# A change to a kernel

A Trainium2 kernel in Tile for eight cores. Each change is traced through the code before it is run; then its result is given, and at the end why.

## The reference

~~~python
import math
import jax, jax.numpy as jnp
from jax import lax
import numpy as np
D_MODEL = 1024
BATCH = 1
SEQ = 512
DEPTH = 1
CHUNK = 64
SSD_DIM = D_MODEL
SSD_HEAD_DIM = 64
SSD_HEADS = SSD_DIM // SSD_HEAD_DIM
SSD_NGROUPS = 2
SSD_STATE = 128
SSD_CONV = 4
POOL_DIM = D_MODEL
POOL_WINDOWS = (2, 4, 8, 16)
POOL_GROUPS = len(POOL_WINDOWS)
POOL_GROUP_DIM = POOL_DIM // POOL_GROUPS
MIX_DIM = SSD_DIM + POOL_DIM
CONV_DIM = SSD_DIM + 2 * SSD_NGROUPS * SSD_STATE
IN_DIM = SSD_DIM + CONV_DIM + SSD_HEADS + POOL_DIM
D_FF = 2816
NORM_EPS = 1e-6
kernel_name = "hybrid_ssd_pool_macaron_block"
def rms_norm(x, g):
    xf = x.astype(jnp.float32)
    y = xf * lax.rsqrt(jnp.mean(xf * xf, axis=-1, keepdims=True) + NORM_EPS)
    return (y * g.astype(jnp.float32)).astype(x.dtype)
def swiglu(h, w_gate, w_up, w_down):
    return (jax.nn.silu(h @ w_gate) * (h @ w_up)) @ w_down
def causal_depthwise_conv(u, w, b):
    c = u.shape[-1]
    y = lax.conv_general_dilated(
        u, w.astype(u.dtype)[:, None, :], window_strides=(1,),
        padding=[(SSD_CONV - 1, 0)], dimension_numbers=('NWC', 'WIO', 'NWC'),
        feature_group_count=c)
    return y + b.astype(u.dtype)
def ssd_chunked_scan(xh, dt, A, Bh, Ch):
    b, s, h, p = xh.shape
    n = Bh.shape[-1]
    c = s // CHUNK
    X = (xh * dt[..., None]).reshape(b, c, CHUNK, h, p)
    Bc = Bh.reshape(b, c, CHUNK, h, n)
    Cc = Ch.reshape(b, c, CHUNK, h, n)
    A_cs = jnp.cumsum((dt * A).reshape(b, c, CHUNK, h).transpose(0, 3, 1, 2), axis=-1)
    causal = jnp.tril(jnp.ones((CHUNK, CHUNK), dtype=bool))
    L = jnp.exp(jnp.where(causal, A_cs[..., :, None] - A_cs[..., None, :], -jnp.inf))
    y_diag = jnp.einsum('bclhn,bcshn,bhcls,bcshp->bclhp', Cc, Bc, L, X)
    decay_states = jnp.exp(A_cs[..., -1:] - A_cs)
    states = jnp.einsum('bclhn,bhcl,bclhp->bchpn', Bc, decay_states, X)
    chunk_decay = jnp.exp(A_cs[..., -1])
    def step(carry, inp):
        st, dec = inp
        return dec[..., None, None] * carry + st, carry
    _, prev = lax.scan(step, jnp.zeros((b, h, p, n), jnp.float32),
                       (states.transpose(1, 0, 2, 3, 4), chunk_decay.transpose(2, 0, 1)))
    prev = prev.transpose(1, 0, 2, 3, 4)
    y_off = jnp.einsum('bclhn,bchpn,bhcl->bclhp', Cc, prev, jnp.exp(A_cs))
    return (y_diag + y_off).reshape(b, s, h, p)
def ssd_group(z, xbc, dt_raw, conv_w, conv_b, dt_bias, a_log, d_skip, ssd_norm):
    b, s, _ = z.shape
    xbc = jax.nn.silu(causal_depthwise_conv(xbc, conv_w, conv_b)).astype(jnp.float32)
    gn = SSD_NGROUPS * SSD_STATE
    xs = xbc[..., :SSD_DIM].reshape(b, s, SSD_HEADS, SSD_HEAD_DIM)
    rep = SSD_HEADS // SSD_NGROUPS
    Bh = jnp.repeat(xbc[..., SSD_DIM:SSD_DIM + gn].reshape(b, s, SSD_NGROUPS, SSD_STATE), rep, axis=2)
    Ch = jnp.repeat(xbc[..., SSD_DIM + gn:].reshape(b, s, SSD_NGROUPS, SSD_STATE), rep, axis=2)
    dt = jax.nn.softplus(dt_raw.astype(jnp.float32) + dt_bias.astype(jnp.float32))
    A = -jnp.exp(a_log.astype(jnp.float32))
    y = ssd_chunked_scan(xs, dt, A, Bh, Ch) + d_skip.astype(jnp.float32)[:, None] * xs
    yg = (y.reshape(b, s, SSD_DIM) * jax.nn.silu(z.astype(jnp.float32))).reshape(b, s, SSD_NGROUPS, -1)
    yg = yg * lax.rsqrt(jnp.mean(yg * yg, axis=-1, keepdims=True) + NORM_EPS)
    return (yg.reshape(b, s, SSD_DIM) * ssd_norm.astype(jnp.float32)).astype(z.dtype)
def multiscale_pool_group(u, pool_w, pool_scale):
    b, s, _ = u.shape
    uf = u.astype(jnp.float32).reshape(b, s, POOL_GROUPS, POOL_GROUP_DIM)
    csp = jnp.pad(jnp.cumsum(uf, axis=1), ((0, 0), (1, 0), (0, 0), (0, 0)))
    t = jnp.arange(s)
    outs = []
    for gi, win in enumerate(POOL_WINDOWS):
        cg = csp[:, :, gi]
        lo = jnp.pad(cg[:, :s + 1 - win], ((0, 0), (win - 1, 0), (0, 0)))
        cnt = jnp.minimum(t + 1, win).astype(jnp.float32)[None, :, None]
        outs.append((cg[:, 1:] - lo) / cnt - uf[:, :, gi])
    pooled = jnp.stack(outs, axis=2)
    y = jnp.einsum('bsgc,gcd->bsgd', pooled, pool_w.astype(jnp.float32)).reshape(b, s, POOL_DIM)
    return (y * pool_scale.astype(jnp.float32)).astype(u.dtype)
def setup_float32(seed: int = 0) -> dict:
    key = jax.random.key(0)
    ks = jax.random.split(key, 24)
    f32 = jnp.float32
    def nrm(k, shape, scale):
        return jax.random.normal(k, shape, f32) * scale
    def gain(k, shape):
        return 1.0 + 0.05 * jax.random.normal(k, shape, f32)
    L = DEPTH
    dt0 = jnp.exp(jax.random.uniform(ks[9], (L, SSD_HEADS), f32) * (math.log(0.1) - math.log(1e-3)) + math.log(1e-3))
    dt_bias = dt0 + jnp.log(-jnp.expm1(-dt0))
    return {
        "x": jax.random.normal(ks[0], (BATCH, SEQ, D_MODEL), f32),
        "ffn1_norm": gain(ks[1], (L, D_MODEL)),
        "ffn1_w_gate": nrm(ks[2], (L, D_MODEL, D_FF), D_MODEL ** -0.5),
        "ffn1_w_up": nrm(ks[3], (L, D_MODEL, D_FF), D_MODEL ** -0.5),
        "ffn1_w_down": nrm(ks[4], (L, D_FF, D_MODEL), D_FF ** -0.5),
        "mix_norm": gain(ks[5], (L, D_MODEL)),
        "w_in": nrm(ks[6], (L, D_MODEL, IN_DIM), D_MODEL ** -0.5),
        "conv_w": nrm(ks[7], (L, SSD_CONV, CONV_DIM), SSD_CONV ** -0.5),
        "conv_b": nrm(ks[8], (L, CONV_DIM), 0.02),
        "dt_bias": dt_bias,
        "a_log": jnp.log(jax.random.uniform(ks[10], (L, SSD_HEADS), f32, 1.0, 16.0)),
        "d_skip": gain(ks[11], (L, SSD_HEADS)),
        "ssd_norm": gain(ks[12], (L, SSD_DIM)),
        "pool_w": nrm(ks[13], (L, POOL_GROUPS, POOL_GROUP_DIM, POOL_GROUP_DIM), POOL_GROUP_DIM ** -0.5),
        "pool_scale": gain(ks[14], (L, POOL_DIM)),
        "w_out": nrm(ks[15], (L, MIX_DIM, D_MODEL), MIX_DIM ** -0.5),
        "ffn2_norm": gain(ks[16], (L, D_MODEL)),
        "ffn2_w_gate": nrm(ks[17], (L, D_MODEL, D_FF), D_MODEL ** -0.5),
        "ffn2_w_up": nrm(ks[18], (L, D_MODEL, D_FF), D_MODEL ** -0.5),
        "ffn2_w_down": nrm(ks[19], (L, D_FF, D_MODEL), D_FF ** -0.5),
        "final_norm": gain(ks[20], (D_MODEL,)),
    }
def reference_float32(x, ffn1_norm, ffn1_w_gate, ffn1_w_up, ffn1_w_down, mix_norm, w_in, conv_w, conv_b,
              dt_bias, a_log, d_skip, ssd_norm, pool_w, pool_scale, w_out, ffn2_norm,
              ffn2_w_gate, ffn2_w_up, ffn2_w_down, final_norm):
    for i in range(DEPTH):
        x = x + 0.5 * swiglu(rms_norm(x, ffn1_norm[i]), ffn1_w_gate[i], ffn1_w_up[i], ffn1_w_down[i])
        h = rms_norm(x, mix_norm[i])
        proj = h @ w_in[i]
        o1 = SSD_DIM
        o2 = o1 + CONV_DIM
        o3 = o2 + SSD_HEADS
        z, xbc, dt_raw, u = proj[..., :o1], proj[..., o1:o2], proj[..., o2:o3], proj[..., o3:]
        y_ssd = ssd_group(z, xbc, dt_raw, conv_w[i], conv_b[i], dt_bias[i], a_log[i], d_skip[i], ssd_norm[i])
        y_pool = multiscale_pool_group(u, pool_w[i], pool_scale[i])
        x = x + jnp.concatenate([y_ssd, y_pool], axis=-1) @ w_out[i]
        x = x + 0.5 * swiglu(rms_norm(x, ffn2_norm[i]), ffn2_w_gate[i], ffn2_w_up[i], ffn2_w_down[i])
    return rms_norm(x, final_norm)
_drawn_inputs = setup_float32
def setup_float32(seed=0):
    import zlib
    import numpy as np
    out = dict(_drawn_inputs(seed))
    spreads = {}
    factors = {'conv_b': 4.047, 'ffn2_norm': 3.817}
    for name, (base, spread) in spreads.items():
        noise = np.random.default_rng([zlib.crc32(name.encode()), seed]).standard_normal(out[name].shape)
        drawn = base * np.exp(spread * noise) if base else spread * noise
        out[name] = __import__('jax').numpy.asarray(drawn.astype(out[name].dtype))
    for name, factor in factors.items():
        out[name] = (out[name] * factor).astype(out[name].dtype)
    return out
def setup_inputs():
    return {k: jnp.asarray(v).astype(jnp.bfloat16) for k, v in setup_float32(0).items()}
def reference(**inputs):
    out = reference_float32(**{k: v.astype(jnp.float32) for k, v in inputs.items()})
    return jax.tree.map(lambda v: v.astype(jnp.bfloat16), out)
~~~

## The kernel

This version passes the check below. Parts that the changes do not touch are left out, as marked.

~~~python
import numpy as np
import ml_dtypes
import concourse.bass as bass
from concourse.masks import make_identity
from concourse import mybir
AF = mybir.ActivationFunctionType
ALU = mybir.AluOpType
AX = mybir.AxisListType
BF = mybir.dt.bfloat16
F32 = mybir.dt.float32
GROUPS = [list(range(8))]
NH = 2
S = 512
D = 1024
TH = S // NH
T = TH // 8
Q = 128 // T
DW = D // Q
KQ = DW // 128
NT = TH // 128
NB = TH // 64
FF = 352
FT = [(0, 128), (128, 128), (256, 96)]
EPS = 1e-6
# ... lines 25 to 41 left out
    pair = (p[:, None] % T) == (p[None, :] % T)
# ... lines 43 to 56 left out
def kernel(tc, ins, outs):
# ... lines 58 to 70 left out
    ):
        def W(shape, dt, name, tag=None):
            return wp.tile(shape, dt, name=name, tag=tag or name)
        def K(shape, dt, tag, bufs=2):
            return kp.tile(shape, dt, name=tag, tag=tag, bufs=bufs)
        def PM():
            return pm.tile([128, 512], F32, name="mm", tag="mm")
        def PS():
            return psm.tile([128, 512], F32, name="sm", tag="sm")
        def PX():
            return pxp.tile([128, 512], F32, name="px", tag="px")
        def PY():
            return pyp_.tile([128, 512], F32, name="py", tag="py")
        DATA = mybir.DependencyInfo(mybir.DependencyClass.Sync, mybir.DependencyReason.DATA)
# ... lines 85 to 87 left out
        dma = nc.sync.dma_start
        chain = []
        gate = [None]
        def cdma(depth=3, **kw):
            d = nc.sync.dma_start(**kw)
            if gate[0] is not None:
                tc.add_manual_dep(d.ins, gate[0].name, DATA, reason="pace loads")
            if len(chain) >= depth:
                tc.add_manual_dep(d.ins, chain[-depth].name, DATA, reason="pace loads")
            chain.append(d.ins)
            return d
        def kview(ap):
            return ap.rearrange("(k p) c -> p k c", p=128)
        xt = [W([128, D], BF, f"xt{i}") for i in range(4)]
        wg1 = W([128, 8, FF], BF, "wg1")
# ... lines 103 to 105 left out
        wgv = kview(ins["ffn1_w_gate"][0])
# ... lines 107 to 111 left out
        epsc = W([128, 1], F32, "epsc")
# ... lines 113 to 115 left out
        first_ = W([128, 1], F32, "first")
        nc.scalar.activation(first_[:], epsc[:], AF.Tanh)
        ones_bf = W([128, 128], BF, "ones_bf")
        nc.vector.memset(ones_bf[:], 1.0)
        def xload(i):
            h, il = divmod(i, NT)
            rows = x[h * TH:(h + 1) * TH, :].rearrange("(s i a) c -> i s a c", s=8, i=NT)
            dma(out=xt[i][:], in_=rows[il])
        prow_ = [0]
        def prows(ap, n, eng=nc.sync):
            eng.dma_start(out=prm[prow_[0]:prow_[0] + n, :], in_=ap)
            prow_[0] += n
        xload(0)
        xload(1)
        for k in (0, 4):
            dma(out=wg1[:, k:k + 4], in_=wgv[:, k:k + 4])
        for k in (0, 4):
            dma(out=wu1[:, k:k + 4], in_=wuv[:, k:k + 4])
        xload(2)
        xload(3)
        wd1 = W([128, 3, D], BF, "wd1")
        dma(out=wd1[:, 0:2, :], in_=ins["ffn1_w_down"][0][0:256, :].rearrange("(j p) d -> p j d", p=128))
        dma(out=wd1[0:96, 2, :], in_=ins["ffn1_w_down"][0][256:352, :])
        dma(out=rest[:], in_=c_rest[:, :])
        wiv = kview(ins["w_in"][0])
        offs = {"B": 2048 + grp * 128, "C": 2304 + grp * 128, "x": 1024 + pid * 128,
                "z": pid * 128, "u": 2576 + pid * 128}
        win = {nm: W([128, 8, 130 if nm == "u" else 128], BF, f"win{nm}") for nm in offs}
        def load_win(nm):
            cdma(out=win[nm][:, :, 0:128], in_=wiv[:, :, bass.ds(offs[nm], 128)])
        load_win("u")
        for nm, eng in (("mix_norm", nc.scalar), ("ffn2_norm", nc.scalar), ("ssd_norm", nc.sync),
                        ("pool_scale", nc.sync)):
# ... lines 149 to 167 left out
        wg2 = W([128, 8, FF], BF, "wg2", "wg1")
        wu2 = W([128, 8, FF], BF, "wu2", "wu1")
        wd2 = W([128, 3, D], BF, "wd2", "wd1")
        gf = W([128, DW], BF, "gf")
        def load_wo(*cs):
            for c in cs:
                for k in range(c * 2, c * 2 + 2):
                    cdma(out=wo[:, k, :], in_=wov[:, k, :])
        def loads1(after):
            gate[0] = after
            load_win("z")
# ... lines 179 to 181 left out
            load_wo(4, 5)
        def loads2(after):
            gate[0] = after
            load_wo(6, 7, 0, 1, 2, 3)
        def loads3(after):
            gate[0] = after
            wgv2 = kview(ins["ffn2_w_gate"][0])
# ... lines 189 to 199 left out
        onesf = W([128, 128], F32, "onesf")
# ... lines 201 to 208 left out
        pair = W([128, 128], F32, "pair")
# ... lines 210 to 218 left out
        for n, pn in enumerate(("dt_bias", "a_log")):
            nc.gpsimd.dma_start(out=hv[:, n, :], in_=ins[pn][0:1, :].to_broadcast([128, 2]))
        for hh in range(2):
            nc.gpsimd.dma_start(out=dsk[hh * 64:(hh + 1) * 64, :],
                                in_=ins["d_skip"][0:1, hh:hh + 1].to_broadcast([64, 1]))
        cv = W([128, 55], F32, "cv")
        def load_cols(src, n, c0):
            pt = PS()[:, 0:n]
            nc.tensor.matmul(pt, lhsT=src[:], rhs=ident[0:n, 0:n], start=True, stop=True)
            nc.vector.tensor_copy(cv[:, c0:c0 + n], pt)
        g1, gm, g3, gs, gp = (cv[:, 8 * n:8 * n + 8] for n in range(5))
        cwc = lambda n, k: cv[:, 40 + n * 4 + k:41 + n * 4 + k]
        cbc = lambda n: cv[:, 52 + n:53 + n]
        I32 = mybir.dt.int32
        epsr = W([128, 2 * T], F32, "epsr")
        nc.gpsimd.memset(epsr[:], 2048 * EPS / 128)
        mhalf = W([128, 2], F32, "mhalf")
        nc.gpsimd.memset(mhalf[:], -0.5)
        def rsqrt(x_, n=1, scale=1.0, eps=0.0):
            xs = K([128, n], F32, f"rq_x{n}", 3)
            y = K([128, n], F32, f"rq_y{n}", 4)
            (nc.gpsimd if eps else nc.vector).tensor_scalar(xs[:], x_, scale, eps, ALU.mult, ALU.add)
            nc.gpsimd.tensor_tensor(y[:], xs[:], mhalf[:, 0:n], ALU.pow)
            return y
        xT = [W([128, 8, TH], BF, f"xT{h}") for h in range(NH)]
        rcol = [W([128, NT], F32, f"rcol{h}") for h in range(NH)]
        rrow = [W([128, TH], F32, f"rrow{h}") for h in range(NH)]
        def s0t(i):
            h, il = divmod(i, NT)
            for hf in range(2):
                pt = (PM() if h == 0 else PS() if il else PY() if hf else PX()).rearrange("p (k t) -> p k t", k=4)
                for k in range(4):
                    kt = hf * 4 + k
                    nc.tensor.matmul(pt[:, k, :], lhsT=xt[i][:, kt * 128:(kt + 1) * 128], rhs=ident[:],
                                     start=True, stop=True)
                if hf == 0:
                    nc.vector.tensor_tensor(
                        xT[h][:, 0:4, il * 128:(il + 1) * 128], pt,
                        g1[:, 0:4].unsqueeze(2).to_broadcast([128, 4, 128]), ALU.mult)
                else:
                    for k in range(4):
                        nc.scalar.activation(xT[h][:, 4 + k, il * 128:(il + 1) * 128], pt[:, k, :], AF.Copy,
                                             scale=g1[:, 4 + k:5 + k])
        def s0s(i, on_act, after=None):
            ss = K([128, 1], F32, "ss", 4)
            junk = K([128, D], BF, f"junk{int(on_act)}", 1)
            if on_act:
                nc.scalar.activation(junk[:], xt[i][:], AF.Square, accum_out=ss[:])
            else:
                d = nc.vector.tensor_tensor_reduce(out=junk[:], in0=xt[i][:], in1=xt[i][:], op0=ALU.mult, op1=ALU.add,
                                                   scale=1.0, scalar=0.0, accum_out=ss[:])
                if after is not None:
                    tc.add_manual_dep(d.ins, after.name, DATA, reason="order")
            return ss
        def s0n(h, sss):
            dg = K([128, TH], BF, "dg")
            for il in range(NT):
                y = rsqrt(sss[il][:], 1, 1.0, D * EPS)
                self_last[0] = nc.vector.tensor_scalar(dg[:, il * 128:(il + 1) * 128], ident32[:], y[:], None, ALU.mult).ins
                nc.gpsimd.tensor_scalar(rcol[h][:, il:il + 1], y[:], 32.0, None, ALU.mult)
            return dg
        def s0r(h, dg):
            pt = PS()[:, 0:TH]
            nc.tensor.matmul(pt, lhsT=ones_bf[:], rhs=dg[:], start=True, stop=True)
            nc.scalar.copy(rrow[h][:], pt)
        dest = {}
        ham = W([128, 17, 8 * T], BF, "ham")
        nc.gpsimd.memset(ham[:, 0], 0.0)
        hamv = ham.rearrange("p r (k t) -> p r k t", k=8)
        core = nc.tensor.partition_id()
# ... lines 289 to 301 left out
        class Exchange:
            def __init__(self):
                self.sem = cc.sems[turn[0] % len(cc.sems)]
                turn[0] += 1
                self.inc, self.dsts = 0, []
# ... lines 307 to 309 left out
            def done(self):
                cc.wait_inc(self.sem, self.inc, acquire=self.dsts)
        def exchange(kind, dst, src, pat):
            ex = Exchange()
            ex.send(kind, dst, src, pat)
            ex.done()
            return dst
        def warm(n):
            pt = PS()
            for _ in range(n):
                nc.tensor.matmul(pt[:, 0:128], lhsT=ones_bf[:], rhs=ones_bf[:], start=True, stop=True,
                                 skip_group_check=True)
        class FFN:
            def __init__(self, h, f, rhs_of, wg, wu, wd, raw=False):
                self.h, self.f, self.rhs, self.w, self.wd, self.raw = h, f, rhs_of, (wg, wu), wd, raw
                self.banks, self.sg, self.hid = {}, {}, {}
            def mm(self, j, gu):
                if j != 1:
                    self.banks[j // 2, gu] = PM()
                f0, fs = FT[j]
                o = (j % 2) * TH
                for k in range(8):
                    mm_ = nc.tensor.matmul(self.banks[j // 2, gu][0:fs, o:o + TH], lhsT=self.w[gu][:, k, f0:f0 + fs],
                                           rhs=self.rhs(k), start=(k == 0), stop=(k == 7), skip_group_check=True)
                self_last[0] = mm_.ins
            def view(self, b, gu):
                n, fs = (2, 128) if b == 0 else (1, 96)
                return n, fs, self.banks[b, gu][0:fs, 0:n * TH]
            def evg(self, b):
                n, fs, v = self.view(b, 0)
                if self.raw:
                    gr = K([128, n * TH], F32, f"gr{n}", 1)
                    nc.vector.tensor_tensor(
                        gr[0:fs].rearrange("f (n t) -> f n t", n=n), v.rearrange("f (n t) -> f n t", n=n),
                        rrow[self.h][0:fs].unsqueeze(1).to_broadcast([fs, n, TH]), ALU.mult)
                    v = gr[0:fs]
                th = K([128, n * TH], BF, f"th{n}")
                nc.scalar.activation(th[0:fs], v, AF.Tanh, scale=0.5)
                self.sg[b] = (th, v)
            def evs(self, b):
                n, fs, _ = self.view(b, 0)
                th, v = self.sg[b]
                self.sg[b] = K([128, n * TH], BF, f"sg{n}")
                nc.vector.scalar_tensor_tensor(self.sg[b][0:fs], th[0:fs], 1.0, v, ALU.add, ALU.mult)
            def evu(self, b):
                n, fs, v = self.view(b, 1)
                hj = K([128, n * TH], BF, f"hid{n}")
                nc.vector.tensor_tensor(hj[0:fs], self.sg[b][0:fs], v, ALU.mult)
                for m in range(n):
                    self.hid[b * 2 + m] = hj[:, m * TH:(m + 1) * TH]
            def down(self, i, between=None):
                pb = K([128, D], BF, "pb", 3)
                pd = [PM(), PM()]
                for js in ((0, 1), (2,)):
                    if between and js == (2,):
                        between()
                    for n in range(2):
                        for j in js:
                            fs = FT[j][1]
                            nc.tensor.matmul(pd[n][:], lhsT=self.hid[j][0:fs, i * 128:(i + 1) * 128],
                                             rhs=self.wd[0:fs, j, n * 512:(n + 1) * 512], start=(j == 0),
                                             stop=(j == 2), skip_group_check=True)
                if self.raw:
                    rc = rcol[self.h][:, i:i + 1]
                    nc.scalar.activation(pb[:, 0:512], pd[0][:], AF.Copy, scale=rc)
                    nc.vector.tensor_scalar(pb[:, 512:1024], pd[1][:], rc, None, ALU.mult)
                else:
                    nc.scalar.copy(pb[:, 0:512], pd[0][:])
                    nc.vector.tensor_copy(pb[:, 512:1024], pd[1][:])
                if i == 0:
                    self.ex = Exchange()
                self.ex.send("rearrange", dest[f"rb{self.f}{self.h}{i}"], pb, "R (S a) f -> S (R a) f")
                if i == NT - 1:
                    self.ex.done()
# ... lines 384 to 399 left out
        def red(f, h, residual, tiles=range(NT), px=None):
            if px is None:
                px = PX()[:, 0:DW]
                nc.tensor.matmul(px, lhsT=ident[:], rhs=residual, start=True, stop=False, skip_group_check=True)
            for i in tiles:
                for q in range(Q):
                    mm = nc.tensor.matmul(px[q * T:(q + 1) * T, :], lhsT=sel[:, i, :],
                                          rhs=dest[f"rb{f}{h}{i}"][:, q * DW:(q + 1) * DW],
                                          start=False, stop=(i == NT - 1), skip_group_check=True)
            self_last[0] = mm.ins
            return px
        self_last = [None]
        def sumsq(px):
            junk = K([128, DW], BF, "junk2", 1)
            ss = K([128, 1], F32, "ss2")
            nc.scalar.activation(junk[:], px, AF.Square, accum_out=ss[:])
            return ss
        def row_rstd(ss, scale=1.0):
            pt = PS()[:, 0:1]
            nc.tensor.matmul(pt, lhsT=onesf[:], rhs=epsc[:], start=True, stop=False)
            nc.tensor.matmul(pt, lhsT=pair[:], rhs=ss[:], start=False, stop=True)
            return rsqrt(pt, 1, scale)
        def split(h, px):
            xb = K([128, DW], BF, "xb")
            nc.vector.tensor_copy(xb[:], px)
            return xb
        def nr1(ss):
            r = row_rstd(ss)
            def rest_():
                dg = K([128, 128], BF, "dg2")
                nc.vector.tensor_scalar(dg[:], ident32[:], r[:], None, ALU.mult)
                return dg
            return rest_
        def nr2(xb, dg, g, name):
            dg = dg()
            pt = PS()[:, 0:KQ * 128].rearrange("p (k q t) -> p k q t", k=KQ, q=Q)
            for k in range(KQ):
                nc.tensor.matmul(pt[:, k, :, :], lhsT=xb[:, k * 128:(k + 1) * 128], rhs=dg[:], start=True, stop=True)
            hs = K([128, 8 * T], BF, "hs")
            hsv = hs.rearrange("p (q k t) -> p k q t", q=Q, k=KQ)
            gv = g.rearrange("p (q k) -> p k q", q=Q)
            for k in range(KQ):
                nc.vector.tensor_tensor(hsv[:, k], pt[:, k], gv[:, k].unsqueeze(2).to_broadcast([128, Q, T]), ALU.mult)
            ha = exchange("repeat", dest[f"ha{name}"], hs, "R p f -> S p R f")
            return ha.rearrange("p r (k t) -> p r k t", k=8)
# ... lines 445 to 462 left out
        def diags():
            for k in range(4):
                nc.scalar.activation(cdiag[:, 0, k, :], ident[:], AF.Copy, scale=cwh[:, k:k + 1])
            nc.scalar.activation(Ddiag[:], ident[:], AF.Copy, scale=dskf[:])
        usb = [W([128, 128], BF, f"usb{i}") for i in range(4)]
        sz = [W([128, TH], BF, f"sz{h}") for h in range(NH)]
# ... lines 469 to 474 left out
        class Mixer:
            def __init__(self, h, ha):
                self.h, self.ha, self.t0, self.g0 = h, ha, h * TH, h * NT
                self.Gs, self.Ms = {}, {}
# ... lines 479 to 531 left out
            def dt2(self):
                prow = PM().rearrange("p (h t) -> p h t", h=2)
                for hh in range(2):
                    for j in range(NT):
                        for s in range(2):
                            nc.tensor.matmul(prow[:, hh, j * 128:TH],
                                             lhsT=dhl[:, s, self.g0 + j, hh:hh + 1].to_broadcast([128, 128]),
                                             rhs=tri1[:, 0:TH - j * 128], start=(j == 0 and s == 0),
                                             stop=(j == NT - 1 and s == 1), skip_group_check=True)
                self.row = K([128, 2, TH], F32, "row")
                nc.scalar.copy(self.row[:], prow)
                self.cm = K([128, 2, NT, 128], F32, "cm")
                for i in range(NT):
                    nc.gpsimd.tensor_tensor(self.cm[:, :, i, :], self.row[:, :, i * 128:(i + 1) * 128],
                                            maskp.unsqueeze(1).to_broadcast([128, 2, 128]), ALU.add)
# ... lines 547 to 555 left out
            def bc2(self):
                pc = PM()[:, 0:128].rearrange("p (n t) -> p n t", n=2)
                for n in range(2):
                    for k in range(4):
                        nc.tensor.matmul(pc[:, n, :], lhsT=cdiag[:, 1 + n, k, :], rhs=self.pbc[:, n, 29 + k:93 + k],
                                         start=(k == 0), stop=(k == 3), skip_group_check=True)
                self.pc = pc
            def bc3(self):
                pc = self.pc
                th = K([128, 2, 64], BF, "thb")
                bcs = K([128, 2, 64], BF, "bcs")
                for n in range(2):
                    nc.scalar.activation(th[:, n, :], pc[:, n, :], AF.Tanh, bias=cbh[:, 1 + n:2 + n])
                nc.vector.tensor_scalar(th[:], th[:], 1.0, None, ALU.add)
                for n in range(2):
                    nc.vector.scalar_tensor_tensor(bcs[:, n, :], pc[:, n, :], cbh[:, 1 + n:2 + n],
                                                   th[:, n, :], ALU.add, ALU.mult)
                exchange("repeat", dest[f"bc{self.h}"], bcs, "R p n f -> S p n R f")
            def proj(self, nm):
                p_ = PM()[:, 0:TH]
                pv = p_.rearrange("p (r t) -> p r t", r=8)
                for k in range(8):
                    nc.tensor.matmul(pv, lhsT=win[nm][:, k, :], rhs=self.ha[:, :, k, :], start=(k == 0),
                                     stop=(k == 7))
                if nm == "z":
                    tz = K([128, TH], BF, "tz")
                    nc.scalar.activation(tz[:], p_, AF.Tanh, scale=0.5)
                    self.z = lambda: nc.vector.scalar_tensor_tensor(sz[self.h][:], tz[:], 1.0, p_, ALU.add, ALU.mult)
                else:
                    nc.vector.tensor_copy(pre["x"][:, 3 + self.t0:3 + self.t0 + TH], p_)
            def conv(self):
                t0 = self.t0
                pc = PM()[:, 0:TH]
                for k in range(4):
                    nc.tensor.matmul(pc, lhsT=cdiag[:, 0, k, :], rhs=pre["x"][:, t0 + k:t0 + k + TH],
                                     start=(k == 0), stop=(k == 3))
                th = K([128, TH], BF, "thc")
                nc.scalar.activation(th[:], pc, AF.Tanh, bias=cbh[:, 0:1])
                self.cx = pc, th
            def conv2(self):
                t0 = self.t0
                pc, th = self.cx
                nc.vector.tensor_scalar(th[:], th[:], 1.0, None, ALU.add)
                nc.vector.scalar_tensor_tensor(act["x"][:, t0:t0 + TH], pc, cbh[:, 0:1], th[:], ALU.add, ALU.mult)
            def xt(self):
                t0, g0 = self.t0, self.g0
                ptx = PM()[:, 0:NT * 128].rearrange("p (i c) -> p i c", i=NT)
                for i in range(NT):
                    nc.tensor.matmul(ptx[:, i, :], lhsT=act["x"][:, t0 + i * 128:t0 + (i + 1) * 128], rhs=ident[:],
                                     start=True, stop=True, skip_group_check=True)
                nc.vector.tensor_tensor(
                    Xd[:, g0:g0 + NT, :].rearrange("p i (h c) -> p i h c", h=2),
                    ptx.rearrange("p i (h c) -> p i h c", h=2),
                    dts[:, g0:g0 + NT, :].unsqueeze(3).to_broadcast([128, NT, 2, 64]), ALU.mult)
                self.py = PY()[:, 0:TH]
                nc.tensor.matmul(self.py, lhsT=Ddiag[:], rhs=act["x"][:, t0:t0 + TH], start=True, stop=False,
                                 skip_group_check=True)
            def G(self, j):
                t0, g0 = self.t0, self.g0
                c0 = max(0, j - g0) * 128
                w = TH - c0
                pg_ = PM()[:, 0:w]
                h, jl = divmod(j, NT)
                nc.tensor.matmul(pg_.rearrange("p (r t) -> p r t", t=64),
                                 lhsT=dest[f"bc{h}"][:, 0, bass.ds(group4 + jl * 2, 2), :].rearrange("p r t -> p (r t)"),
                                 rhs=dest[f"bc{self.h}"][:, 1, bass.ds(group4 + c0 // 64, w // 64), :],
                                 start=True, stop=True)
                E = K([128, 2, TH], BF, "E", 3)
                M = K([128, 2, TH], BF, "M", 3)
                for hh in range(2):
                    b_ = (ncx if j < g0 else ncs)[:, j, hh:hh + 1]
                    if j < g0:
                        nc.scalar.activation(E[:, hh, 0:w], self.row[:, hh, :], AF.Exp, bias=b_)
                    elif w > 128:
                        nc.scalar.activation(E[:, hh, 128:w], self.row[:, hh, c0 + 128:TH], AF.Exp, bias=b_)
                if j >= g0:
                    for hh in range(2):
                        nc.scalar.activation(E[:, hh, 0:128], self.cm[:, hh, j - g0, :], AF.Exp, bias=ncs[:, j, hh:hh + 1])
                self.Gs[j] = (E, pg_)
                self.Ms[j] = (M, c0, w)
            def M(self, j):
                (E, pg_), (M, c0, w) = self.Gs[j], self.Ms[j]
                nc.vector.tensor_tensor(M[:, :, 0:w], E[:, :, 0:w], pg_.unsqueeze(1).to_broadcast([128, 2, w]),
                                        ALU.mult)
            def Y(self, j):
                M, c0, w = self.Ms[j]
                for hh in range(2):
                    nc.tensor.matmul(self.py[hh * 64:(hh + 1) * 64, c0:TH], lhsT=Xd[:, j, hh * 64:(hh + 1) * 64],
                                     rhs=M[:, hh, 0:w], start=False, stop=(j == self.g0 + NT - 1),
                                     skip_group_check=True)
            def gate(self):
                yg = K([128, 8, T], BF, "yg")
                nc.vector.tensor_tensor(yg[:].rearrange("p r t -> p (r t)"), self.py, sz[self.h][:], ALU.mult)
                exchange("rearrange", dest[f"yr{self.h}"], yg, "R p S f -> S p R f")
            def rp1(self):
                pr = dest[f"pr{self.h}"]
                pyp = PS()[:, 0:8 * T].rearrange("p (k t) -> p k t", k=8)
                for g in range(4):
                    for dd in range(2):
                        for c in range(2):
                            nc.tensor.matmul(pyp[:, g * 2 + dd, :],
                                             lhsT=wpool[:, g * 2 + c, dd * 128:(dd + 1) * 128],
                                             rhs=pr[:, g * 2 + c, :], start=(c == 0), stop=(c == 1),
                                             skip_group_check=True)
                self.ypT = K([128, 8, T], BF, "ypT")
                self.yp = lambda: nc.vector.tensor_tensor(self.ypT[:], pyp, gp.unsqueeze(2).to_broadcast([128, 8, T]), ALU.mult)
            def wout(self, src, k0, last):
                for k in range(8):
                    for q in range(Q):
                        nc.tensor.matmul(self.px[q * T:(q + 1) * T, :], lhsT=src[:, k, :],
                                         rhs=wo[:, k0 + k, q * DW:(q + 1) * DW], start=False,
                                         stop=(last and k == 7), skip_group_check=True)
            def rp2(self):
                self.px = PX()[:, 0:DW]
                for k in range(8):
                    for q in range(Q):
                        nc.tensor.matmul(self.px[q * T:(q + 1) * T, :], lhsT=self.ypT[:, k, :],
                                         rhs=wo[:, 8 + k, q * DW:(q + 1) * DW], start=(k == 0), stop=(k == 7),
                                         skip_group_check=True)
# ... lines 675 to 677 left out
            def rs(self):
                yr = dest[f"yr{self.h}"]
                sq = K([128, 8, T], BF, "sq")
                ygg = K([128, 8, T], BF, "ygg")
                self.sqi = nc.vector.tensor_tensor(sq[:], yr[:], yr[:], ALU.mult).ins
                nc.gpsimd.tensor_tensor(ygg[:], yr[:], gsh[:].unsqueeze(2).to_broadcast([128, 8, T]), ALU.mult)
                self.sq, self.ygg = sq, ygg
            def rs2(self):
                sq, ygg = self.sq, self.ygg
                self.S = PM().rearrange("p (g c) -> p g c", g=2)
                ps_ = PS()[:, 0:2]
                def part(g):
                    for k in range(g * 4, g * 4 + 4):
                        for q in range(Q):
                            nc.tensor.matmul(self.S[q * T:(q + 1) * T, g, :], lhsT=ygg[:, k, :],
                                             rhs=wo[:, k, q * DW:(q + 1) * DW], start=(k % 4 == 0),
                                             stop=(k % 4 == 3), skip_group_check=True)
                nc.tensor.matmul(ps_, lhsT=onesf[:], rhs=epsr[:, 0:2], start=True, stop=False, skip_group_check=True)
                for k in range(8):
                    for q in range(Q):
                        nc.tensor.matmul(ps_[q * T:(q + 1) * T, k // 4:k // 4 + 1], lhsT=sq[:, k, :],
                                         rhs=ones_bf[:, 0:1], start=False, stop=(k % 4 == 3), skip_group_check=True)
                part(0)
                part(1)
                self.r = rsqrt(ps_, 2)
            def join(self):
                xs = K([128, DW], F32, "xs", 1)
                nc.vector.scalar_tensor_tensor(xs[:], self.S[:, 0], self.r[:, 0:1], self.xp[:], ALU.mult, ALU.add)
                xb = K([128, DW], BF, "xb")
                nc.vector.scalar_tensor_tensor(xb[:], self.S[:, 1], self.r[:, 1:2], xs[:], ALU.mult, ALU.add)
                return xb
        def finish1(ss):
            r32 = row_rstd(ss, 1.0 / 1024)
            return r32
        def finish2(h, px, r32):
            ob = K([128, DW], BF, "ob")
            nc.vector.scalar_tensor_tensor(ob[:], px, r32[:], gf[:], ALU.mult, ALU.mult)
            oa = exchange("repeat", dest[f"oa{h}"], ob, "R p f -> S p R f")
            ov = out[0].rearrange("(h r t) (q f) -> h q t r f", h=NH, r=8, q=Q)
            for q in range(Q):
                eng = nc.scalar if h == 1 and q % 2 else nc.sync
                eng.dma_start(out=ov[h, q], in_=oa[q * T:(q + 1) * T])
        ET = mybir.EngineType
        with (
            tc.collective(replica_groups=GROUPS, shared_outs=[t[:] for t in dest.values()], sems=8) as cc,
            tc.manual_schedule(engines={ET.PE, ET.Activation, ET.Pool, ET.DVE}),
        ):
            warm(22)
            load_cols(prm0, 8, 0)
            s0t(0)
            warm(4)
            s0t(1)
            dg = s0n(0, [s0s(0, True), s0s(1, False)])
            A = FFN(0, "a", lambda k: xT[0][:, k, :], wg1, wu1, wd1, True)
            B = FFN(1, "a", lambda k: xT[1][:, k, :], wg1, wu1, wd1, True)
            A.mm(0, 0)
            A.mm(1, 0)
            A.mm(2, 0)
            A.mm(0, 1)
            ss2 = s0s(2, True)
            s0r(0, dg)
            s0t(2)
            A.evg(0)
            A.mm(1, 1)
            A.evg(1)
            s0t(3)
            A.evs(0)
            A.mm(2, 1)
            A.evu(0)
            A.evs(1)
# ... lines 748 to 752 left out
            A.down(1)
            B.mm(1, 0)
            loads1(self_last[0])
            s0r(1, dg)
            params()
            B.evg(0)
            B.mm(0, 1)
            B.evs(0)
            B.mm(1, 1)
            B.evu(0)
            pxA = red("a", 0, xres[0][:])
            ssA = sumsq(pxA)
            xbA = split(0, pxA)
            B.mm(2, 0)
            dgA = nr1(ssA)
            B.evg(1)
            B.mm(2, 1)
            loads2(self_last[0])
            B.evs(1)
            haA = nr2(xbA, dgA, gm, "m0")
            B.evu(1)
            diags()
            B.down(0)
            B.down(1)
            MA = Mixer(0, haA)
            MA.bc1()
            MA.u()
            loads3(self_last[0])
            MA.soft()
            MA.proj("x")
            pxB = red("a", 1, xres[1][:])
            ssB = sumsq(pxB)
            MA.pool()
            MA.bc2()
            MA.dt1()
            dgB = nr1(ssB)
            MA.bc3()
            xbB = split(1, pxB)
            MA.dt2()
            MA.conv()
            haB = nr2(xbB, dgB, gm, "m1")
            MA.conv2()
            MA.proj("z")
            MA.rp1()
            MA.G(0)
            MA.G(1)
            MA.yp()
            MA.xt()
            MA.M(0)
            MA.z()
            MA.M(1)
            MA.rp2()
            MA.Y(0)
            MA.Y(1)
            MA.gate()
            MA.rp3(xbA)
            MB = Mixer(1, haB)
            MB.bc1()
            MB.u()
            MA.rs()
            MB.soft()
            MB.proj("x")
            MA.rs2()
            MB.pool()
            MB.bc2()
            MB.bc3()
            MB.dt1()
            MB.dt2()
            xbA = MA.join()
            ssA = sumsq(xbA[:])
            MB.conv()
            MB.rp1()
            dgA = nr1(ssA)
            MB.conv2()
            MB.yp()
            MB.G(0)
            MB.G(1)
            MB.proj("z")
            haA = nr2(xbA, dgA, g3, "f0")
            A = FFN(0, "b", lambda k: haA[:, :, k, :].rearrange("p s (i a) -> p i s a", i=NT), wg2, wu2, wd2)
            MB.xt()
            MB.M(0)
            MB.M(1)
            MB.z()
            MB.rp2()
            MB.G(2)
            MB.G(3)
            MB.M(2)
            MB.M(3)
            MB.Y(0)
            MB.Y(1)
            MB.Y(2)
            MB.Y(3)
            MB.gate()
            MB.rp3(xbB)
            A.mm(0, 0)
            A.mm(1, 0)
            MB.rs()
            A.evg(0)
            A.evs(0)
            A.mm(0, 1)
            MB.rs2()
            A.mm(1, 1)
            xbB = MB.join()
            ssB = sumsq(xbB[:])
# ... lines 858 to 867 left out
            B = FFN(1, "b", lambda k: haB[:, :, k, :].rearrange("p s (i a) -> p i s a", i=NT), wg2, wu2, wd2)
            B.mm(0, 0)
            B.mm(1, 0)
            B.evg(0)
            B.evs(0)
            B.mm(0, 1)
            pxA = red("b", 0, xbA[:])
            ssA = sumsq(pxA)
            B.mm(1, 1)
            B.evu(0)
            r32 = finish1(ssA)
            B.mm(2, 0)
            B.evg(1)
            B.evs(1)
            B.mm(2, 1)
            B.evu(1)
            finish2(0, pxA, r32)
            B.down(0)
            B.down_last(1)
            root = K([128, 1], F32, "root")
            nc.scalar.activation(root[:], epsc[:], AF.Sqrt)
            warm(8)
            pxB = red("b", 1, xbB[:])
            ssB = sumsq(pxB)
            pt = PS()[:, 0:1]
            nc.tensor.matmul(pt, lhsT=onesf[:], rhs=epsc[:], start=True, stop=False)
            nc.tensor.matmul(pt, lhsT=pair[:], rhs=ssB[:], start=False, stop=True)
            root = K([128, 1], F32, "root")
            nc.scalar.activation(root[:], pt, AF.Sqrt, scale=1.0 / D)
            r32 = K([128, 1], F32, "r32")
            nc.vector.reciprocal(r32[:], root[:])
            finish2(1, pxB, r32)
~~~

## The check

Each version is built for the chip and then run in the instruction-level simulator with its race detector on. The run must end, and the outputs must be finite and agree with the reference within bounds. A version can fail by a data race, a semaphore race, a deadlock, NaN or inf, wrong values, a read of memory that it has not written, or a refusal by the build. The simulator fills memory that was never written with NaN and refuses most reads of bytes that still belong to an earlier tile. Tile gives a tile its slot at its first write; tiles of one tag take their slots in the order in which the code first writes them, while other ready work may be reordered; a deadlock over slots is found when the kernel is built. The race detector takes semaphore waits and drains, with what follows from them, as order. Queue order serves between TensorE's matmuls and transposes, except in the row-tile case below; on another engine it does not order a compute instruction's write after an earlier compute instruction's read, whatever the distance. It also counts as data races, when nothing orders them, two engines on one PSUM bank and 32-partition quadrant, reads included; two matmuls from different row tiles of one tiling mode into one bank and quadrant; and two Pool instructions in which different Q7 cores both read or both write the same 16 partitions, the cores being counted from each operand's start partition. A wait on an engine's compute instruction covers its earlier compute instructions. Most reads of SBUF or PSUM bytes last written under another tensor's name are refused, padding included.

## Change 1, to the kernel above

~~~diff
--- before.py
+++ after.py
@@ -127,8 +127,8 @@
             prow_[0] += n
         xload(0)
         xload(1)
-        for k in (0, 4):
-            dma(out=wg1[:, k:k + 4], in_=wgv[:, k:k + 4])
+        for k in range(0, 8, 2):
+            dma(out=wg1[:, k:k + 2], in_=wgv[:, k:k + 2])
         for k in (0, 4):
             dma(out=wu1[:, k:k + 4], in_=wuv[:, k:k + 4])
         xload(2)
@@ -230,14 +230,12 @@
         cwc = lambda n, k: cv[:, 40 + n * 4 + k:41 + n * 4 + k]
         cbc = lambda n: cv[:, 52 + n:53 + n]
         I32 = mybir.dt.int32
-        epsr = W([128, 2 * T], F32, "epsr")
-        nc.gpsimd.memset(epsr[:], 2048 * EPS / 128)
         mhalf = W([128, 2], F32, "mhalf")
         nc.gpsimd.memset(mhalf[:], -0.5)
-        def rsqrt(x_, n=1, scale=1.0, eps=0.0):
+        def rsqrt(x_, n=1, scale=1.0, eps=0.0, sbuf=False):
             xs = K([128, n], F32, f"rq_x{n}", 3)
             y = K([128, n], F32, f"rq_y{n}", 4)
-            (nc.gpsimd if eps else nc.vector).tensor_scalar(xs[:], x_, scale, eps, ALU.mult, ALU.add)
+            (nc.gpsimd if sbuf else nc.vector).tensor_scalar(xs[:], x_, scale, eps, ALU.mult, ALU.add)
             nc.gpsimd.tensor_tensor(y[:], xs[:], mhalf[:, 0:n], ALU.pow)
             return y
         xT = [W([128, 8, TH], BF, f"xT{h}") for h in range(NH)]
@@ -273,7 +271,7 @@
         def s0n(h, sss):
             dg = K([128, TH], BF, "dg")
             for il in range(NT):
-                y = rsqrt(sss[il][:], 1, 1.0, D * EPS)
+                y = rsqrt(sss[il][:], 1, 1.0, D * EPS, True)
                 self_last[0] = nc.vector.tensor_scalar(dg[:, il * 128:(il + 1) * 128], ident32[:], y[:], None, ALU.mult).ins
                 nc.gpsimd.tensor_scalar(rcol[h][:, il:il + 1], y[:], 32.0, None, ALU.mult)
             return dg
@@ -323,14 +321,15 @@
             def __init__(self, h, f, rhs_of, wg, wu, wd, raw=False):
                 self.h, self.f, self.rhs, self.w, self.wd, self.raw = h, f, rhs_of, (wg, wu), wd, raw
                 self.banks, self.sg, self.hid = {}, {}, {}
-            def mm(self, j, gu):
-                if j != 1:
+            def mm(self, j, gu, k0=0, k1=8):
+                if j != 1 and k0 == 0:
                     self.banks[j // 2, gu] = PM()
                 f0, fs = FT[j]
                 o = (j % 2) * TH
-                for k in range(8):
+                for k in range(k0, k1):
                     mm_ = nc.tensor.matmul(self.banks[j // 2, gu][0:fs, o:o + TH], lhsT=self.w[gu][:, k, f0:f0 + fs],
-                                           rhs=self.rhs(k), start=(k == 0), stop=(k == 7), skip_group_check=True)
+                                           rhs=self.rhs(k), start=(k == 0 and not (j == 1 and k1 < 8)), stop=(k == 7),
+                                           skip_group_check=True)
                 self_last[0] = mm_.ins
             def view(self, b, gu):
                 n, fs = (2, 128) if b == 0 else (1, 96)
@@ -416,9 +415,8 @@
             return ss
         def row_rstd(ss, scale=1.0):
             pt = PS()[:, 0:1]
-            nc.tensor.matmul(pt, lhsT=onesf[:], rhs=epsc[:], start=True, stop=False)
-            nc.tensor.matmul(pt, lhsT=pair[:], rhs=ss[:], start=False, stop=True)
-            return rsqrt(pt, 1, scale)
+            nc.tensor.matmul(pt, lhsT=pair[:], rhs=ss[:], start=True, stop=True)
+            return rsqrt(pt, 1, scale, scale * D * EPS)
         def split(h, px):
             xb = K([128, DW], BF, "xb")
             nc.vector.tensor_copy(xb[:], px)
@@ -579,8 +577,7 @@
                                      stop=(k == 7))
                 if nm == "z":
                     tz = K([128, TH], BF, "tz")
-                    nc.scalar.activation(tz[:], p_, AF.Tanh, scale=0.5)
-                    self.z = lambda: nc.vector.scalar_tensor_tensor(sz[self.h][:], tz[:], 1.0, p_, ALU.add, ALU.mult)
+                    self.tz = tz, p_
                 else:
                     nc.vector.tensor_copy(pre["x"][:, 3 + self.t0:3 + self.t0 + TH], p_)
             def conv(self):
@@ -620,7 +617,12 @@
                                  lhsT=dest[f"bc{h}"][:, 0, bass.ds(group4 + jl * 2, 2), :].rearrange("p r t -> p (r t)"),
                                  rhs=dest[f"bc{self.h}"][:, 1, bass.ds(group4 + c0 // 64, w // 64), :],
                                  start=True, stop=True)
-                E = K([128, 2, TH], BF, "E", 3)
+                self.Gs[j] = pg_
+            def E(self, j):
+                t0, g0 = self.t0, self.g0
+                c0 = max(0, j - g0) * 128
+                w = TH - c0
+                E = K([128, 2, TH], BF, "E", 4)
                 M = K([128, 2, TH], BF, "M", 3)
                 for hh in range(2):
                     b_ = (ncx if j < g0 else ncs)[:, j, hh:hh + 1]
@@ -631,14 +633,13 @@
                 if j >= g0:
                     for hh in range(2):
                         nc.scalar.activation(E[:, hh, 0:128], self.cm[:, hh, j - g0, :], AF.Exp, bias=ncs[:, j, hh:hh + 1])
-                self.Gs[j] = (E, pg_)
-                self.Ms[j] = (M, c0, w)
+                self.Ms[j] = (E, M, c0, w)
             def M(self, j):
-                (E, pg_), (M, c0, w) = self.Gs[j], self.Ms[j]
+                pg_, (E, M, c0, w) = self.Gs[j], self.Ms[j]
                 nc.vector.tensor_tensor(M[:, :, 0:w], E[:, :, 0:w], pg_.unsqueeze(1).to_broadcast([128, 2, w]),
                                         ALU.mult)
             def Y(self, j):
-                M, c0, w = self.Ms[j]
+                _, M, c0, w = self.Ms[j]
                 for hh in range(2):
                     nc.tensor.matmul(self.py[hh * 64:(hh + 1) * 64, c0:TH], lhsT=Xd[:, j, hh * 64:(hh + 1) * 64],
                                      rhs=M[:, hh, 0:w], start=False, stop=(j == self.g0 + NT - 1),
@@ -647,6 +648,12 @@
                 yg = K([128, 8, T], BF, "yg")
                 nc.vector.tensor_tensor(yg[:].rearrange("p r t -> p (r t)"), self.py, sz[self.h][:], ALU.mult)
                 exchange("rearrange", dest[f"yr{self.h}"], yg, "R p S f -> S p R f")
+            def tanhz(self):
+                tz, p_ = self.tz
+                nc.scalar.activation(tz[:], p_, AF.Tanh, scale=0.5)
+            def z(self):
+                tz, p_ = self.tz
+                nc.vector.scalar_tensor_tensor(sz[self.h][:], tz[:], 1.0, p_, ALU.add, ALU.mult)
             def rp1(self):
                 pr = dest[f"pr{self.h}"]
                 pyp = PS()[:, 0:8 * T].rearrange("p (k t) -> p k t", k=8)
@@ -692,14 +699,13 @@
                             nc.tensor.matmul(self.S[q * T:(q + 1) * T, g, :], lhsT=ygg[:, k, :],
                                              rhs=wo[:, k, q * DW:(q + 1) * DW], start=(k % 4 == 0),
                                              stop=(k % 4 == 3), skip_group_check=True)
-                nc.tensor.matmul(ps_, lhsT=onesf[:], rhs=epsr[:, 0:2], start=True, stop=False, skip_group_check=True)
                 for k in range(8):
                     for q in range(Q):
                         nc.tensor.matmul(ps_[q * T:(q + 1) * T, k // 4:k // 4 + 1], lhsT=sq[:, k, :],
-                                         rhs=ones_bf[:, 0:1], start=False, stop=(k % 4 == 3), skip_group_check=True)
+                                         rhs=ones_bf[:, 0:1], start=(k % 4 == 0), stop=(k % 4 == 3), skip_group_check=True)
                 part(0)
                 part(1)
-                self.r = rsqrt(ps_, 2)
+                self.r = rsqrt(ps_, 2, 1.0, 2048 * EPS)
             def join(self):
                 xs = K([128, DW], F32, "xs", 1)
                 nc.vector.scalar_tensor_tensor(xs[:], self.S[:, 0], self.r[:, 0:1], self.xp[:], ALU.mult, ALU.add)
@@ -714,9 +720,13 @@
             nc.vector.scalar_tensor_tensor(ob[:], px, r32[:], gf[:], ALU.mult, ALU.mult)
             oa = exchange("repeat", dest[f"oa{h}"], ob, "R p f -> S p R f")
             ov = out[0].rearrange("(h r t) (q f) -> h q t r f", h=NH, r=8, q=Q)
-            for q in range(Q):
-                eng = nc.scalar if h == 1 and q % 2 else nc.sync
-                eng.dma_start(out=ov[h, q], in_=oa[q * T:(q + 1) * T])
+            def store(after=None):
+                for q in range(Q):
+                    eng = nc.scalar if h == 1 and q % 2 else nc.sync
+                    d = eng.dma_start(out=ov[h, q], in_=oa[q * T:(q + 1) * T])
+                    if after is not None:
+                        tc.add_manual_dep(d.ins, after.name, DATA, reason="after the last exchange")
+            return store
         ET = mybir.EngineType
         with (
             tc.collective(replica_groups=GROUPS, shared_outs=[t[:] for t in dest.values()], sems=8) as cc,
@@ -725,14 +735,13 @@
             warm(22)
             load_cols(prm0, 8, 0)
             s0t(0)
-            warm(4)
             s0t(1)
             dg = s0n(0, [s0s(0, True), s0s(1, False)])
             A = FFN(0, "a", lambda k: xT[0][:, k, :], wg1, wu1, wd1, True)
             B = FFN(1, "a", lambda k: xT[1][:, k, :], wg1, wu1, wd1, True)
-            A.mm(0, 0)
-            A.mm(1, 0)
-            A.mm(2, 0)
+            for k in range(0, 8, 2):
+                for j in range(3):
+                    A.mm(j, 0, k, k + 2)
             A.mm(0, 1)
             ss2 = s0s(2, True)
             s0r(0, dg)
@@ -763,13 +772,15 @@
             pxA = red("a", 0, xres[0][:])
             ssA = sumsq(pxA)
             xbA = split(0, pxA)
-            B.mm(2, 0)
+            B.mm(2, 0, 0, 4)
             dgA = nr1(ssA)
+            B.mm(2, 0, 4, 8)
             B.evg(1)
-            B.mm(2, 1)
+            B.mm(2, 1, 0, 4)
             loads2(self_last[0])
+            haA = nr2(xbA, dgA, gm, "m0")
             B.evs(1)
-            haA = nr2(xbA, dgA, gm, "m0")
+            B.mm(2, 1, 4, 8)
             B.evu(1)
             diags()
             B.down(0)
@@ -790,17 +801,20 @@
             xbB = split(1, pxB)
             MA.dt2()
             MA.conv()
+            MA.E(0)
+            MA.E(1)
             haB = nr2(xbB, dgB, gm, "m1")
+            MA.rp1()
+            MA.yp()
             MA.conv2()
             MA.proj("z")
-            MA.rp1()
+            MA.tanhz()
             MA.G(0)
             MA.G(1)
-            MA.yp()
+            MA.M(0)
             MA.xt()
-            MA.M(0)
+            MA.M(1)
             MA.z()
-            MA.M(1)
             MA.rp2()
             MA.Y(0)
             MA.Y(1)
@@ -815,30 +829,35 @@
             MA.rs2()
             MB.pool()
             MB.bc2()
+            xbA = MA.join()
             MB.bc3()
+            ssA = sumsq(xbA[:])
             MB.dt1()
             MB.dt2()
-            xbA = MA.join()
-            ssA = sumsq(xbA[:])
+            dgA = nr1(ssA)
             MB.conv()
+            MB.E(0)
+            MB.E(1)
             MB.rp1()
-            dgA = nr1(ssA)
+            MB.yp()
+            haA = nr2(xbA, dgA, g3, "f0")
+            A = FFN(0, "b", lambda k: haA[:, :, k, :].rearrange("p s (i a) -> p i s a", i=NT), wg2, wu2, wd2)
             MB.conv2()
-            MB.yp()
             MB.G(0)
             MB.G(1)
+            MB.E(2)
+            MB.E(3)
+            MB.M(0)
             MB.proj("z")
-            haA = nr2(xbA, dgA, g3, "f0")
-            A = FFN(0, "b", lambda k: haA[:, :, k, :].rearrange("p s (i a) -> p i s a", i=NT), wg2, wu2, wd2)
+            MB.tanhz()
             MB.xt()
-            MB.M(0)
             MB.M(1)
-            MB.z()
-            MB.rp2()
             MB.G(2)
             MB.G(3)
             MB.M(2)
+            MB.rp2()
             MB.M(3)
+            MB.z()
             MB.Y(0)
             MB.Y(1)
             MB.Y(2)
@@ -878,16 +897,17 @@
             r32 = finish1(ssA)
             B.mm(2, 0)
             B.evg(1)
+            store0 = finish2(0, pxA, r32)
             B.evs(1)
             B.mm(2, 1)
             B.evu(1)
-            finish2(0, pxA, r32)
             B.down(0)
             B.down_last(1)
             root = K([128, 1], F32, "root")
             nc.scalar.activation(root[:], epsc[:], AF.Sqrt)
             warm(8)
             pxB = red("b", 1, xbB[:])
+            store0(self_last[0])
             ssB = sumsq(pxB)
             pt = PS()[:, 0:1]
             nc.tensor.matmul(pt, lhsT=onesf[:], rhs=epsc[:], start=True, stop=False)
@@ -896,4 +916,4 @@
             nc.scalar.activation(root[:], pt, AF.Sqrt, scale=1.0 / D)
             r32 = K([128, 1], F32, "r32")
             nc.vector.reciprocal(r32[:], root[:])
-            finish2(1, pxB, r32)
+            finish2(1, pxB, r32)()
~~~

### Trace

1. Hunks in diff order.
 - wg1 loads in four DMAs of two k slices.
 - `epsr` is removed. `rsqrt` gains `sbuf`, which picks the engine; `s0n` passes True.
 - `FFN.mm` gains `k0,k1`, a guarded bank allocation and a new `start`.
 - `row_rstd` drops the epsilon matmul and passes `scale * D * EPS`.
 - `proj("z")` stores `tz, p_`; `tanhz` and `z` become methods.
 - `G` is split into `G` (bank) and `E` (exponentials); tag E goes from 3 to 4 bufs.
 - `rs2` drops the epsilon matmul, and `start` becomes `k % 4 == 0`.
 - `finish2` returns `store`, with an optional manual dep.
 - The schedule is reordered and `warm(4)` removed.

2. wg1: k = 0, 2, 4, 6 write slices 0:2, 2:4, 4:6, 6:8, so all eight are covered. These use plain `dma`, so `chain` is unaffected.

3. Does any caller now send PSUM to Pool? `s0n` passes `sss[il][:]`, an SBUF K tile, with sbuf True, so Pool as before. `row_rstd` passes a PSUM `pt` with nonzero eps but sbuf False, so `nc.vector`. `rs2` does the same with `ps_`. The PSUM page bars GpSimd from PSUM; the new flag keeps it out. The `pow` on Pool reads only `xs` and `mhalf`, both SBUF, and `mhalf[:, 0:2]` fits n=2.

4. Is epsilon the same number? The memset of `epsc` is not printed, but the last tail uses ones times epsc, then scale 1/D, consistent with 128·epsc = D·EPS. The new form is `x*scale + scale*D*EPS`, equal to scale·(x + D·EPS). In `rs2` the old addend was 128·2048·EPS/128 = 2048·EPS, and the new one is 2048·EPS. The values agree, and no printed line still reads `epsr`.

5. `rs2` flags. T = 32 and Q = 4, so each q writes one quadrant of the `ps_` bank. k=0: start, column 0, quadrants 0 to 3. k=1..3 add. k=4: start clears the whole bank's bits in that quadrant, then writes column 1. Does that damage column 0? The PSUM page of the Trainium skill says `first_mm` clears bits, not data, and column 0 receives nothing after k=3. k=5..7 add to column 1. Both sums stand.

6. The interleaved `A.mm`. Trip k=0: j=0 allocates banks[0,0] and starts, clearing bits on all four quadrants, then writes columns 0:256. j=1 has k0=0, k1=2: no allocation, and `start=(k == 0 and not (j == 1 and k1 < 8))` is False. Columns 256:512 have clear bits, so k=0 overwrites and k=1 adds. j=2 allocates banks[1,0] and starts, with fs=96. Middle trip k=4: `k0 == 0` is false and start is False everywhere, so all add. Last trip k=6,7: j=1 has k1=8, but k is never 0, so no start. Would a second `first_mm` have wiped j=0's open group? Yes, and the new condition is what avoids it. All these matmuls use K=128, so no row tiles differ, and TensorE order is enough between them.
 Whole-k calls: `B.mm(1,0)` has k1=8, so it starts at k=0, after j=0's eight are complete; bits are cleared, data stay.

7. `B.mm(2, 0, 0, 4)` allocates and `(4, 8)` reuses the bank; the `nr1` between uses PS. `B.mm(2, 1, 0, 4)` and `(4, 8)` enclose `nr2`, again PS. `evg(1)` follows the second half of gate and `evu(1)` the second half of up. `loads2(self_last[0])` gates on a half-way matmul, earlier in PE order; it only paces loads into `wo`. wg2/wu2 take their slots in `loads3`, later in the code than every wg1/wu1 read of B.

8. `G`/`E`/`M`/`Y` data. `Gs[j]` is the bank, and `Ms[j]` is (E, M, c0, w). `M` unpacks `pg_, (E, M, c0, w)` and `Y` unpacks `_, M, c0, w`. Every `M(j)` follows both `G(j)` and `E(j)`: MA E0 E1, G0 G1, M0 M1; MB E0 E1, G0 G1, E2 E3, M0, M1, G2 G3, M2, M3. `row` and `cm` come from `dt2`, which precedes E for both halves. `ncs`/`ncx` lie in lines partly left out (dt1); that method is called before E. For j=3, c0=128 and w=128: only the `cm` activations write 0:128, and `M` reads 0:128.

9. E and M slots. E's first writes: MA0, MA1, MB0, MB1 fill four; MB2 takes MA0's slot, already read by MA.M(0). M has 3 bufs with first writes in M(j): MB.M(3) may need M0's slot, released by MB.Y(0). Could that cycle? Y(0) on PE follows rp2 and needs M(0), Xd and py, none after M(3) on DVE. `z` stands behind M(3) but only `gate` needs it. No cycle. E adds 1024 B a partition and epsr returns 256 B.

10. PM slots (bufs is not printed; the old MA order held z, G0 and G1 while allocating xt, so at least 4). New MA: conv, z, G0, G1, then xt reuses conv's bank, freed by conv2 ahead of it on DVE. MB: conv a, G0 b, G1 c, z d; xt takes a after conv2; G2 takes b after M0; G3 takes a after the Xd product or c after M1. DVE order is conv2, M0, Xd, M1, M2, M3, z, so each release precedes what depends on the allocation. After G3, `A.mm(0,0)` needs another bank; M1 to M3 and z all come earlier on DVE.

11. `z`: `tanhz` reads p_ on ScalarE, then `z` reads tz and p_ on VectorE. The read of tz is a data dependency, so the two accesses to that bank are ordered. `sz` is written before `gate` in both halves.

12. PS: rp1's `pyp` is now consumed by `yp` at once. In MA, `nr2` consumes its own PS before rp1; in MB `nr2` comes after `yp`. `MA.join` moved before bc3: S, r and xp are produced by rs2 and rp3, earlier in the code. `ssA` and `nr1` follow it. xb's third tile still follows rp3(xbA).

13. Exchange order decides the semaphore turns. The f0 `nr2` moved across conv2, G0, G1 and z, none of which exchanges. The oa0 exchange moved before evs/evu, still ahead of B.down. So turns and increments are unchanged on every core.

14. `store0(self_last[0])`: the dep is on red's last matmul. red needs B's sends, issued earlier in the code; finish2(1) comes later. The manual dep has the form already used in `cdma`. `oa` for h=0 is its own dest tensor, so the delayed read meets no overwriter. finish2(1) calls `()` with no dep.

15. Weighing: every suspicion closed. The riskiest new access is A.mm j=1 accumulating with no start in a bank shared with j=0's open group; it is closed by j=0's start at k=0, which clears the whole bank first, and by the `k1 < 8` condition. What remains unseen is the pool sizes and space. The forecast is that the version should pass.

Verdict before the run: it passes the check (chance of passing: 86 in 100).

### Result

The version passed the check.

## Why change 1 passed

A near version gave wrong values:

~~~text
AssertionError: relative error 1.022118e-01 > 2e-2
assert 0.10221178955030462 < 0.02
~~~

From that version to this one:

~~~diff
--- before.py
+++ after.py
@@ -329,5 +329,6 @@
                 for k in range(k0, k1):
                     mm_ = nc.tensor.matmul(self.banks[j // 2, gu][0:fs, o:o + TH], lhsT=self.w[gu][:, k, f0:f0 + fs],
-                                           rhs=self.rhs(k), start=(k == 0), stop=(k == 7), skip_group_check=True)
+                                           rhs=self.rhs(k), start=(k == 0 and not (j == 1 and k1 < 8)), stop=(k == 7),
+                                           skip_group_check=True)
                 self_last[0] = mm_.ins
             def view(self, b, gu):
~~~

The place that could most easily have broken is the interleaved `A.mm(j, 0, k, k + 2)`. Blocks j=0 and j=1 share `self.banks[0, 0]`, columns 0:256 and 256:512, and both accumulation groups are now open at once. The deciding rule is from the PSUM skill page: a matmul with `first_mm` clears the written bits of the whole 2 KiB bank in the quadrants it writes, so two groups open there cannot both start.

`start=(k == 0 and not (j == 1 and k1 < 8))` lets only j=0 start. Its k=0 clears the bits, so j=1's k=0 finds columns 256:512 clear and overwrites, and its k=1 to 7 add.

The near version has `start=(k == 0)`. There j=1's k=0 clears the bits of columns 0:256 after j=0 has summed k=0 and 1. On the next trip j=0's k=2 overwrites, so two of eight slices are lost for the first 128 gate features of half 0. That is finite and wrong, which fits `relative error 1.022118e-01 > 2e-2`; only this expression differs. Before the change j=0 finished all eight slices before j=1 started, so clearing its bits did no harm.

On a chip. No chip run of this version is shown, and a pass in the simulator leaves that open.

The trace in hindsight. Step 6 decided it: it found that j=1 shares the bank with j=0's open group, asked whether a second start would wipe that group, and closed it with the new condition. The near version's error confirms that answer. The result settles the open doubts of step 10, where the number of PM slots is not printed, and of step 15 on the pool sizes and space. Steps 7, 8, 12 and 14 leaned in part on left-out lines (`loads3`, `dt1`, `rp3`, `down_last`).

To carry over. When matmul accumulation groups that share a PSUM bank and quadrant are interleaved over k, check that only the first matmul issued there has `start`, and that the other group's columns are disjoint and begin with clear bits (or, on trn2, that a VectorE memset of the region to 0 comes first and no matmul there has `start`).
